# A change to a kernel

A Trainium2 kernel in Tile for eight cores. Each change is traced through the code before it is run; then its result is given, and at the end why.

## The inputs

From the reference program:

~~~python
D_MODEL = 1024
BATCH = 1
SEQ = 1024
DEPTH = 2
N_META = 16
HEAD_DIM = 64
N_HEADS = D_MODEL // HEAD_DIM
N_A_LAYERS = DEPTH // 2
N_B_LAYERS = DEPTH - N_A_LAYERS
DECAY_LORA = 64
ICLR_LORA = 64
VRES_LORA = 32
Q_BLOCK = 128
NORM_EPS = 1e-6
GN_EPS = 64e-5
A_IN_WIDTH = 4 * D_MODEL + DECAY_LORA + ICLR_LORA
kernel_name = "yoco_rwkv7_fox_hybrid"
_drawn_inputs = setup_float32
def setup_float32(seed: int = 0) -> dict:
    key = jax.random.key(0)
    ks = iter(jax.random.split(key, 40))
    D, H, NA, NB = D_MODEL, N_HEADS, N_A_LAYERS, N_B_LAYERS
    def nrm(shape, scale):
        return scale * jax.random.normal(next(ks), shape, jnp.float32)
    def unif(shape):
        return jax.random.uniform(next(ks), shape, jnp.float32, 0.05, 0.95)
    return {
        "x": nrm((BATCH, SEQ, D), 1.0),
        "meta_tokens": nrm((N_META, D), 1.0),
        "a_norm": 1.0 + nrm((NA, D), 0.1),
        "a_w_in": nrm((NA, D, A_IN_WIDTH), D ** -0.5),
        "a_shift_mu": unif((NA, A_IN_WIDTH)),
        "a_vres_down": nrm((NA - 1, D, VRES_LORA), D ** -0.5),
        "a_vres_mu": unif((NA - 1, VRES_LORA)),
        "a_vres_up": nrm((NA - 1, VRES_LORA, D), VRES_LORA ** -0.5),
        "a_vres_bias": 0.5 + nrm((NA - 1, D), 0.1),
        "a_decay_up": nrm((NA, DECAY_LORA, D), 0.5 * DECAY_LORA ** -0.5),
        "a_decay_bias": -0.5 + nrm((NA, D), 0.5),
        "a_iclr_up": nrm((NA, ICLR_LORA, D), ICLR_LORA ** -0.5),
        "a_iclr_bias": nrm((NA, D), 0.1),
        "a_k_k": 0.85 + nrm((NA, D), 0.05),
        "a_k_a": 1.0 + nrm((NA, D), 0.05),
        "a_r_k": nrm((NA, D), 0.1),
        "a_gn_w": 1.0 + nrm((NA, D), 0.1),
        "a_gn_b": nrm((NA, D), 0.02),
        "a_w_out": nrm((NA, D, D), 0.5 * D ** -0.5),
        "kv_norm": 1.0 + nrm((D,), 0.1),
        "kv_w": nrm((D, 2 * D + H), D ** -0.5),
        "kv_f_bias": 3.0 + nrm((H,), 0.5),
        "k_norm": 1.0 + nrm((HEAD_DIM,), 0.1),
        "b_norm": 1.0 + nrm((NB, D), 0.1),
        "b_w_in": nrm((NB, D, 2 * D), D ** -0.5),
        "b_q_norm": 1.0 + nrm((NB, HEAD_DIM), 0.1),
        "b_w_out": nrm((NB, D, D), 0.5 * D ** -0.5),
    }
def setup_float32(seed=0):
    import zlib
    import numpy as np
    out = dict(_drawn_inputs(seed))
    spreads = {}
    factors = {'meta_tokens': 3.75,
     'a_decay_up': 3.6,
     'a_iclr_bias': 5.31,
     'a_k_k': 8.0,
     'a_k_a': 4.152,
     'a_gn_b': 8.0,
     'kv_norm': 4.775,
     'kv_f_bias': 2.835,
     'k_norm': 8.0,
     'b_norm': 4.862,
     'b_q_norm': 7.581}
    for name, (base, spread) in spreads.items():
        noise = np.random.default_rng([zlib.crc32(name.encode()), seed]).standard_normal(out[name].shape)
        drawn = base * np.exp(spread * noise) if base else spread * noise
        out[name] = __import__('jax').numpy.asarray(drawn.astype(out[name].dtype))
    for name, factor in factors.items():
        out[name] = (out[name] * factor).astype(out[name].dtype)
    return out
def setup_inputs():
    return {k: jnp.asarray(v).astype(jnp.bfloat16) for k, v in setup_float32(0).items()}
~~~

## The kernel

This version passes the check below. Parts that the changes do not touch are left out, as marked.

~~~python
import contextlib
import numpy as np
import ml_dtypes
import concourse.bass as bass
from concourse import mybir
F32, BF, FH = mybir.dt.float32, mybir.dt.bfloat16, mybir.dt.float16
ACT = mybir.ActivationFunctionType
OP = mybir.AluOpType
X = mybir.AxisListType.X
C8 = ("core_a", "core_b", "hbm")
GROUPS = [list(range(8))]
CW = 0.6065306597126334
DBG = None
def input_shard_spec():
    s = {}
    for n in ("a_decay_up", "a_iclr_up"):
        s[n] = (None, None, C8)
    for n in ("a_decay_bias", "a_iclr_bias", "a_k_k", "a_k_a", "a_r_k", "a_gn_w", "a_gn_b"):
        s[n] = (None, C8)
    s["kv_f_bias"] = (C8,)
    return s
def _consts():
    i = np.arange(128)
    eye = np.eye(128)
    bd = (i[:, None] // 64 == i[None, :] // 64).astype(np.float64)
    lt = (i[:, None] < i[None, :]).astype(np.float64)
    le = (i[:, None] <= i[None, :]).astype(np.float64)
# ... lines 28 to 32 left out
    sel[np.arange(96), np.arange(96) + 2] = 1.0
    neg_m = np.where(i[:, None] >= 16, -1e30, 0.0) + np.zeros((128, 128))
    sw = np.zeros((128, 2))
    sw[0, 1] = sw[1, 0] = 1.0
    cb = np.concatenate([eye, bd, neg_s, neg_t, sel, bd2, neg_m], 1).astype(ml_dtypes.bfloat16)
    ch = np.concatenate([eye, lt, le, bd / 64, np.ones((128, 1))], 1).astype(np.float16)
    cf = np.concatenate([le, np.ones((128, 128)), eye, sw], 1).astype(np.float32)
    return cb, ch, cf
def kernel(tc, ins, outs):
    nc = tc.nc
    T, V, S, G, SP = nc.tensor, nc.vector, nc.scalar, nc.gpsimd, nc.sync
    pid_sp = nc.sync.partition_id()
    pid_act = nc.scalar.partition_id()
    cb_np, ch_np, cf_np = _consts()
    cbd = nc.inline_tensor(cb_np, name="cbd")
    chd = nc.inline_tensor(ch_np, name="chd")
    cfd = nc.inline_tensor(cf_np, name="cfd")
    es = contextlib.ExitStack()
    with es:
        _build(tc, ins, outs, es, nc, T, V, S, G, SP, pid_sp, pid_act, cbd, chd, cfd)
def _build(tc, ins, outs, es, nc, T, V, S, G, SP, pid_sp, pid_act, cbd, chd, cfd):
    cp = es.enter_context(tc.sbuf_pool(name="cp", bufs=1))
    pp = es.enter_context(tc.psum_pool(name="pp", bufs=2))
    def slot(tag):
        return lambda shape, dt=F32: pp.tile(shape, dt, name=tag, tag=tag)
    pj_ = slot("psj")
    US = [slot(f"u{i}") for i in range(3)]
    ps = US[0]
    cb = cp.tile([128, 740], BF, name="cb")
    ch = cp.tile([128, 513], FH, name="ch")
    cf = cp.tile([128, 386], F32, name="cf")
    eyeB, maskbd, negS, negT = (cb[:, 128 * i:128 * i + 128] for i in range(4))
    selA, bd2 = cb[:, 512:610], cb[:, 610:612]
    eyeH = ch[:, 0:128]
    mask2 = ch[:, 128:384].rearrange("p (a b) -> p a b", b=128)
    bd64 = ch[:, 384:512]
    onesH = ch[:, 512:513]
    triF, onesF, eyeF, swF = cf[:, 0:128], cf[:, 128:256], cf[:, 256:384], cf[0:2, 384:386]
    negM = cb[:, 612:740]
    bp = es.enter_context(tc.sbuf_pool(name="bp", bufs=1, reuse_waits="tile"))
    scp = es.enter_context(tc.sbuf_pool(name="scp", bufs=1, reuse_waits="tile"))
    up = es.enter_context(tc.sbuf_pool(name="up", bufs=2, reuse_waits="tile"))
    esA = contextlib.ExitStack()
    wp = esA.enter_context(tc.sbuf_pool(name="wp", bufs=1, reuse_waits="tile"))
    ep = esA.enter_context(tc.sbuf_pool(name="ep", bufs=2, reuse_waits="tile"))
    xt = wp.tile([128, 1024], BF, name="xt")
    mt = wp.tile([2, 1024], BF, name="mt")
    gr = cp.tile([8, 128], BF, name="gr")
    SP.dma_start(out=xt[:], in_=ins["x"][0, bass.ds(pid_sp * 128, 128), :])
    SP.dma_start(out=ch[:, 0:128], in_=chd[:, 0:128])
    SP.dma_start(out=mt[:], in_=ins["meta_tokens"][bass.ds(pid_sp * 2, 2), :])
    SP.dma_start(out=gr[:], in_=ins["a_norm"][0].rearrange("(k p) -> k p", p=128))
    wA = wp.tile([128, 8, 640], BF, name="wA")
    win = ins["a_w_in"][0].rearrange("(k p) n -> p k n", p=128)
    SP.dma_start(out=wA[:, :, 512:640], in_=win[:, :, 4096:4224])
    for i in (1, 0):
        SP.dma_start(out=wA[:, :, i * 128:(i + 1) * 128], in_=win[:, :, bass.ds(pid_sp * 128 + i * 1024, 128)])
    nhalf = cp.tile([128, 8], F32, name="nhalf")
    V.memset(nhalf[:], -0.5)
    epsc = cp.tile([128, 1], F32, name="epsc")
    V.memset(epsc[:], 1e-6)
    ss = wp.tile([128, 4], F32, name="ss")
    V.memset(ss[:], 1.0)
    junk = wp.tile([128, 1024], BF, name="junk")
    xn = wp.tile([128, 1024], FH, name="xn")
    mn = wp.tile([2, 1024], FH, name="mn")
    xh = wp.tile([128, 8, 130], FH, name="xh")
    xg_ = wp.tile([128, 8, 8, 130], FH, name="xg_")
# ... lines 101 to 107 left out
    gA = cp.tile([128, 8], F32, name="gA")
    pvg = ps([128, 8])
    eyeBx = cp.tile([8, 8], BF, name="eyeBx")
# ... lines 111 to 113 left out
    pt = [ps([128, 4, 128], FH) for _ in range(2)]
# ... lines 115 to 121 left out
    V.tensor_tensor(xh[:, :, 0:2], ptm[:], gA[:].unsqueeze(2).broadcast_to([128, 8, 2]), OP.mult)
    def exch(dst, src, **kw):
        with tc.collective(replica_groups=GROUPS, shared_outs=[dst], sems=1) as cc:
            inc = cc.remote_dma_broadcast_einops(dst, src, remote_sem=cc.sems[0], **kw)
            cc.wait_inc(cc.sems[0], inc, acquire=[dst])
# ... lines 127 to 129 left out
    VR = 30
    vrow = cp.tile([VR, 128], BF, name="vrow")
    mu = ins["a_shift_mu"][0]
    VN = {nm: i for i, nm in enumerate(("mur", "muk", "muv", "muz", "muw", "a_decay_bias", "a_iclr_bias", "a_k_k", "a_k_a", "a_r_k", "a_gn_w", "a_gn_b", "k_norm", "b_q_norm"))}
    G.dma_start(out=vrow[0:4, :], in_=mu[0:4096].rearrange("(i c) -> i c", i=4)[:, pid_g_ds])
    G.dma_start(out=vrow[4:5, :], in_=mu[4096:4224].unsqueeze(0))
    lora_b = wp.tile([128, 128], BF, name="lora_b")
    SP.dma_start(out=lora_b[0:64, :], in_=ins["a_decay_up"][0])
    SP.dma_start(out=lora_b[64:128, :], in_=ins["a_iclr_up"][0])
    for nm in ("a_decay_bias", "a_iclr_bias", "a_k_k", "a_k_a", "a_r_k", "a_gn_w", "a_gn_b"):
        G.dma_start(out=vrow[VN[nm]:VN[nm] + 1, :], in_=ins[nm][0].unsqueeze(0))
    for nm in ("k_norm", "b_q_norm"):
        src = ins[nm] if nm == "k_norm" else ins[nm][0]
        G.dma_start(out=vrow[VN[nm]:VN[nm] + 1, :].rearrange("o (a b) -> o a b", a=2), in_=src[:].unsqueeze(0).unsqueeze(0).broadcast_to([1, 2, 64]))
    gK, gB = 14, 22
    for base, ap in ((gK, ins["kv_norm"]), (gB, ins["b_norm"][0])):
        G.dma_start(out=vrow[base:base + 8, :], in_=ap[:].rearrange("(k p) -> k p", p=128))
    SP.dma_start(out=cb[:], in_=cbd[:])
    SP.dma_start(out=ch[:, 128:513], in_=chd[:, 128:513])
    gwr = cp.tile([128, 128], BF, name="gwr")
    G.dma_start(out=gwr[:], in_=ins["a_gn_w"][0].unsqueeze(0).broadcast_to([128, 128]))
    fbb = cp.tile([128, 2], BF, name="fbb")
    G.dma_start(out=fbb[:], in_=ins["kv_f_bias"][:].unsqueeze(0).broadcast_to([128, 2]))
    V.tensor_copy(wA[:, 0, 256:257], xh[:, 7, 129:130])
    for i in (2, 3):
        SP.dma_start(out=wA[:, :, i * 128:(i + 1) * 128], in_=win[:, :, bass.ds(pid_sp * 128 + i * 1024, 128)])
    NP = 1152
    rst = scp.tile([128, 272], F32, name="rst")
# ... lines 158 to 160 left out
    tmu = [wp.tile([128, 1041], FH, name=f"tmu{i}") for i in range(5)]
    for i in range(5):
        G.memset(tmu[i][:, 0:1], 0.0)
    vec = cp.tile([128, VR], F32, name="vec")
# ... lines 165 to 167 left out
    lora = wp.tile([128, 128], FH, name="lora")
    V.tensor_copy(lora[:], lora_b[:])
    fb = cp.tile([128, 2], F32, name="fb")
    for h in range(2):
        V.tensor_copy(fb[:, h:h + 1], fbb[:, 1 - h:2 - h])
    gwb = scp.tile([128, 128], FH, name="gwb")
    V.tensor_copy(gwb[:], gwr[:])
    def v_(nm):
        return vec[:, VN[nm]:VN[nm] + 1]
    dv = cp.tile([128, 24], F32, name="dv")
# ... lines 178 to 186 left out
    bd2r = cp.tile([128, 2], FH, name="bd2r")
# ... lines 188 to 190 left out
    EARLY_ACT = []
    def order(later, earlier):
        tc.add_manual_dep(later.ins, earlier.ins.name, mybir.DependencyInfo(mybir.DependencyClass.NoSync, mybir.DependencyReason.DATA), reason="activation table order")
    sh = [scp.tile([128, NP], FH, name=f"sh{i}") for i in range(4)]
    rT, kT, vT, zT = sh
    ar = scp.tile([128, 9, 2, 128], BF, name="ar")
    bt = scp.tile([128, NP], BF, name="bt")
    kt = scp.tile([128, NP], BF, name="kt")
    sz = scp.tile([128, NP], FH, name="sz")
    rn2 = scp.tile([128, 9, 2], F32, name="rn2")
    bon = scp.tile([128, 9, 2], F32, name="bon")
    scn = scp.tile([128, 9], F32, name="scn")
    mids = scp.tile([128, 10], F32, name="mids")
    ends = scp.tile([128, 9], F32, name="ends")
    V.memset(mids[:], 0.0)
    chunks = [(112, 384), (384, 640), (640, 896), (896, 1152)]
    def chunk_gen(ci):
        ps = pj_
# ... lines 209 to 215 left out
        wl = ep.tile([128, 272], FH, name="wl")
        def proj(blk):
            pj = pj_([128, 272])
            for k in range(8):
                ws = wA[:, k, blk * 128:(blk + 1) * 128]
                T.matmul(pj[:, off:n], ws, xg_[:, 2 * ci:2 * ci + 2, k, 2:130], start=(k == 0), stop=(k == 7))
            for k in range(8 if ci == 0 else 0):
                T.matmul(pj[:, 0:16], wA[:, k, blk * 128:(blk + 1) * 128], xg_[:, :, k, 0:2], start=(k == 0), stop=(k == 7))
            S.activation(tmu[blk][:, 1 + t0:1 + t1], pj[:, :n], ACT.Copy, scale=mus[blk])
            PJ[blk] = pj
        def shift(blk):
            dst = wl[:, :n] if blk == 4 else sh[blk][:, a0:a1]
            V.scalar_tensor_tensor(dst, PJ[blk][:, :n], omus[blk], tmu[blk][:, t0:t1], OP.mult, OP.add)
        PJ = {}
# ... lines 230 to 242 left out
        lw = ep.tile([128, 272], F32, name="lw")
        EARLY_ACT.append(S.activation(lw[:, :n], pu[:, :n], ACT.Tanh, bias=dv[:, 6:7], scale=0.5))
        tha = ep.tile([128, 272], FH, name="tha")
# ... lines 246 to 250 left out
        cl = ep.tile([128, 272], F32, name="cl")
# ... lines 252 to 258 left out
        cx = ep.tile([128, 272], F32, name="cx")
        G.tensor_tensor(cx[:, :n], cl[:, :n], lw[:, :n], OP.subtract)
        fa = ep.tile([128, 272], FH, name="fa")
        G.tensor_scalar(fa[:, :n], tha[:, :n], dv[:, 8:9], dv[:, 9:10], OP.mult, OP.add)
        na = ep.tile([128, 272], FH, name="na")
# ... lines 264 to 267 left out
        E = ep.tile([128, 272], F32, name="E")
        Ei = ep.tile([128, 272], F32, name="Ei")
        Ex = ep.tile([128, 272], F32, name="Ex")
        kc, rc, vc, zc = kT[:, a0:a1], rT[:, a0:a1], vT[:, a0:a1], zT[:, a0:a1]
        S.activation(Ei[:, :n], cl[:, :n], ACT.Exp, scale=-1.0)
        S.activation(E[:, :n], cl[:, :n], ACT.Exp)
        kp = ep.tile([128, 272], FH, name="kp")
        G.tensor_tensor(kp[:, :n], kc, fa[:, :n], OP.mult)
        nb = ep.tile([128, 272], FH, name="nb")
# ... lines 277 to 281 left out
        sq = ep.tile([128, 272], BF, name="sq")
# ... lines 283 to 292 left out
        rk = ep.tile([128, 272], FH, name="rk")
# ... lines 294 to 306 left out
        thz = ep.tile([128, 272], FH, name="thz")
        EARLY_ACT.append(S.activation(thz[:, :n], zc, ACT.Tanh))
        V.scalar_tensor_tensor(sz[:, a0:a1], thz[:, :n], 1.0, zc, OP.add, OP.mult)
    READY = [0]
    def cends(sl):
        t9 = ep.tile([128, 4], F32, name="t9b")
        m = sl.stop - sl.start
        G.tensor_tensor(t9[:, :m], ends[:, sl], mids[:, sl.start + 1:sl.stop + 1], OP.add)
        S.activation(scn[:, sl], t9[:, :m], ACT.Exp)
        READY[0] = sl.stop
    oTA = bp.tile([128, 8, 98], FH, name="oTA")
    oTB = bp.tile([128, 8, 32], FH, name="oTB")
    St = {}
    def unit_gen(u):
        ps, z_ = US[u % 3], str(u % 3)
        n = 16 if u == 0 else 128
        c0 = 128 - n
        sl = slice(u * 128 + c0, (u + 1) * 128)
        xy = up.tile([128, 2, 3, 128], BF, name="xy0"+z_)
        xy0 = xy
        gm = up.tile([128, 2, 2, 128], FH, name="gm"+z_)
# ... lines 328 to 341 left out
        vtok = up.tile([128, 128], FH, name="vtok"+z_)
        S.copy(vtok[:n, :], ptv[:n, :])
        Rr = up.tile([128, 2, 128], BF, name="Rr0"+z_)
        S.copy(Rr[:n, 0, :], ptb[:n, 0, :])
        tok = up.tile([128, 2, 128], BF, name="tok"+z_)
        V.tensor_tensor(tok[:n, 0, :].rearrange("p (h i) -> p h i", h=2), ptb[:n, 1, :].rearrange("p (h i) -> p h i", h=2), rn2[:n, u, :].unsqueeze(2).broadcast_to([n, 2, 64]), OP.mult)
        S.copy(tok[:n, 1, :], ptb[:n, 2, :])
        vb = up.tile([128, 128], FH, name="vb"+z_)
# ... lines 350 to 355 left out
        pav = ps([128, 128])
        for h in range(2):
            T.matmul(pav[:n, 64 * h:64 * h + 64], gm[:n, h, 0, :n], vtok[:n, 64 * h:64 * h + 64], start=True, stop=True)
        V.tensor_copy(Rr[:n, 1, :], pav[:n, :])
        yield
        lev = 0
        while (1 << lev) < n:
            px = None
            if (2 << lev) < n:
# ... lines 365 to 370 left out
                xn_ = up.tile([128, 2, 2, 128], BF, name="xy"+z_, bufs=3)
# ... lines 372 to 376 left out
            onact = lev in (1, 4)
# ... lines 378 to 383 left out
            R2 = up.tile([128, 2, 128], BF, name="Rr"+z_, bufs=3)
# ... lines 385 to 395 left out
        GT = up.tile([128, 128], BF, name="GT"+z_)
        S.copy(GT[:, :n], pgt[:, :n])
        if 0 < u < 8:
# ... lines 399 to 401 left out
            MT = up.tile([128, 128], BF, name="MT"+z_)
# ... lines 403 to 406 left out
        if u < 8:
# ... lines 408 to 412 left out
            Sn = up.tile([128, 128], BF, name="Sbd", bufs=3)
            V.scalar_tensor_tensor(Sn[:], pS[:], scn[:, u:u + 1], maskbd, OP.mult, OP.mult)
            St[u] = Sn
        py = ps([128, 128])
# ... lines 417 to 422 left out
        st6 = up.tile([128, 2, 6], F32, name="st6"+z_)
        mv = up.tile([128, 2, 2], F32, name="mv"+z_)
# ... lines 425 to 428 left out
        rs = up.tile([128, 2, 2], F32, name="rs"+z_)
# ... lines 430 to 435 left out
        yn = up.tile([128, 128], FH, name="yn"+z_)
# ... lines 437 to 440 left out
        yn2 = up.tile([128, 128], FH, name="yn2"+z_)
# ... lines 442 to 462 left out
    wo = bp.tile([128, 8, 1024], BF, name="wo")
    xo = [bp.tile([128, 1024], BF, name=f"xo{i}") for i in range(2)]
    w2r = bp.tile([128, 8, 514], BF, name="w2r")
    w2 = bp.tile([128, 8, 514], FH, name="w2")
    wk, wv, wf, wq, wz = w2[:, :, 0:128], w2[:, :, 128:256], w2[:, :, 256:258], w2[:, :, 258:386], w2[:, :, 386:514]
    def late_loads():
        for i in range(2):
            G.memset(xo[i][:], 0.0)
        V.tensor_copy(wo[:, 0, 0:1], kt[:, 383:384])
        V.tensor_copy(w2r[:, 0, 0:1], kt[:, 383:384])
        SP.dma_start(out=wo[:], in_=ins["a_w_out"][0].rearrange("(k p) n -> p k n", p=128))
        SP.dma_start(out=xo[0][0:96, :], in_=ins["x"][0, bass.ds(pid_sp * 96, 96), :])
        SP.dma_start(out=xo[0][96:98, :], in_=ins["meta_tokens"][bass.ds(pid_sp * 2, 2), :])
        SP.dma_start(out=xo[1][0:32, :], in_=ins["x"][0, bass.ds(pid_sp * 32 + 768, 32), :])
        kvw = ins["kv_w"].rearrange("(k p) n -> p k n", p=128)
        bwi = ins["b_w_in"][0].rearrange("(k p) n -> p k n", p=128)
        SP.dma_start(out=w2r[:, :, 0:128], in_=kvw[:, :, bass.ds(pid_sp * 128, 128)])
        SP.dma_start(out=w2r[:, :, 128:256], in_=kvw[:, :, bass.ds(pid_sp * 128 + 1024, 128)])
        SP.dma_start(out=w2r[:, :, 256:258], in_=kvw[:, :, bass.ds(pid_sp * 2 + 2048, 2)])
        SP.dma_start(out=w2r[:, :, 258:386], in_=bwi[:, :, bass.ds(pid_sp * 128, 128)])
        SP.dma_start(out=w2r[:, :, 386:514], in_=bwi[:, :, bass.ds(pid_sp * 128 + 1024, 128)])
        SP.dma_start(out=cf[:], in_=cfd[:])
    def late_scale():
        for k in range(8):
            for (c0, c1, v0) in ((0, 258, gK), (258, 514, gB)):
                V.tensor_scalar(w2[:, k, c0:c1], w2r[:, k, c0:c1], vec[:, v0 + k:v0 + k + 1], None, OP.mult)
            yield
    WO_ = (98, 32)
    oR = [bp.tile([128, 8, WO_[i]], FH, name=f"oR{i}") for i in range(2)]
    hT = [bp.tile([128, 8, WO_[i]], FH, name=f"hT{i}") for i in range(2)]
    hsq = [bp.tile([128, 8, WO_[i]], FH, name=f"hsq{i}") for i in range(2)]
    hn = [bp.tile([128, 8, WO_[i]], FH, name=f"hn{i}") for i in range(2)]
    rsc = bp.tile([128, 4], F32, name="rsc")
    rsb = bp.tile([128, 2, 128], F32, name="rsb")
    L = {}
    def ex1(i):
        exch(oR[i][:], (oTA, oTB)[i][:], rearrange="R p S f -> S p R f")
    def h_gen(i):
        w = WO_[i]
        for g in range(2):
            ph = pj_([128, 4, 98])
            for dd in range(4):
                d = 4 * g + dd
                po = ph[:, dd, :w]
                ds_ = slice(d * 128, (d + 1) * 128)
                for k in range(8):
                    T.matmul(po, wo[:, k, ds_], oR[i][:, k, :], start=(k == 0), stop=False, skip_group_check=True)
                T.matmul(po, xo[i][:, ds_], selA if i == 0 else eyeB[:, 0:32], start=False, stop=True, skip_group_check=True)
                if dd == 1:
                    yield
            S.copy(hT[i][:, 4 * g:4 * g + 4, :], ph[:, :, :w])
            V.tensor_tensor(hsq[i][:, 4 * g:4 * g + 4, :], hT[i][:, 4 * g:4 * g + 4, :], hT[i][:, 4 * g:4 * g + 4, :], OP.mult)
            yield
        pss = pj_([128, 512])
        for d in range(8):
            T.matmul(pss[:w, 0:1], hsq[i][:, d, :], onesH[:, 0:1], start=(d == 0), stop=(d == 7), skip_group_check=True)
        V.tensor_scalar(rsc[:w, 2 * i:2 * i + 1], pss[:w, 0:1], 1.0 / 1024, 1e-6, OP.mult, OP.add)
        G.tensor_tensor(rsc[:w, 2 * i:2 * i + 1], rsc[:w, 2 * i:2 * i + 1], nhalf[:w, 0:1], OP.pow)
        V.tensor_copy(rsb[:w, i, :], rsc[:w, 2 * i:2 * i + 1].broadcast_to([w, 128]))
        yield
        prs = pj_([128, 512])
        T.matmul(prs[:, :w], rsb[:w, i, :], eyeF[:w, :w], start=True, stop=True)
        V.tensor_tensor(hn[i][:], hT[i][:], prs[:, :w].unsqueeze(1).broadcast_to([128, 8, w]), OP.mult)
        if DBG:
            DBG(f"hT{i}", hT[i][:])
            DBG(f"hn{i}", hn[i][:])
        yield
    def ex2(i):
        exch(L["hg"][i][:].rearrange("p r k t -> p r (k t)"), hn[i][:].rearrange("p k t -> p (k t)"), repeat="R p f -> S p R f")
    GN = (400, 384, 256)
    def ln_(*a, **k):
        order(S.activation(*a, **k), L["pre"])
    GB = (3, 3, 2)
    def open_c():
        dp = es.enter_context(tc.sbuf_pool(name="dp", bufs=1, reuse_waits="tile"))
        L["d2"] = es.enter_context(tc.sbuf_pool(name="d2", bufs=2, reuse_waits="tile"))
        L["at"] = es.enter_context(tc.sbuf_pool(name="at", bufs=4, reuse_waits="tile"))
        L["hg"] = [dp.tile([128, 8, 8, WO_[i]], FH, name=f"hg{i}") for i in range(2)]
        L["ka"] = [[dp.tile([128, GN[i]], FH, name=f"ka{h}{i}") for i in range(3)] for h in range(2)]
        L["qa"] = [[dp.tile([128, 128 * GB[i]], FH, name=f"qa{h}{i}") for i in range(3)] for h in range(2)]
        L["vt"] = [dp.tile([128, 4, 2, 65], FH, name=f"vt{i}") for i in range(3)]
        L["sz2"] = [dp.tile([128, 384], FH, name=f"sz2{i}") for i in range(3)]
        L["fl"] = [dp.tile([128, 4, 2], F32, name=f"fl{i}") for i in range(3)]
        L["nlf"] = [dp.tile([128, 4, 2], F32, name=f"nlf{i}") for i in range(3)]
        L["acc"] = dp.tile([128, 13, 2], F32, name="acc")
        L["gT"] = [dp.tile([128, 768 - 512 * i], FH, name=f"gT{i}") for i in range(2)]
        L["gR"] = [dp.tile([128, 8, 96 - 64 * i], FH, name=f"gR{i}") for i in range(2)]
        L["orow"] = [dp.tile([96 - 64 * i, 1024], BF, name=f"orow{i}") for i in range(2)]
        L["oall"] = [wo[0:96, :, :], wo[96:128, :, :]]
        L["wo2"] = dp.tile([128, 8, 1024], BF, name="wo2")
        L["mc"] = [dp.tile([128, 2, 64], FH, name=f"mc{i}") for i in range(8)]
        L["ca"] = [dp.tile([128, 4, 2, 64], FH, name=f"ca{i}") for i in range(3)]
        SP.dma_start(out=L["wo2"][:], in_=ins["b_w_out"][0].rearrange("(k p) n -> p k n", p=128))
        pre = S.preload_act_table_set("natural_log_exp_and_others")
        for a in EARLY_ACT:
            order(pre, a)
        L["pre"] = pre
    def init_c():
        for i in range(3):
            for h in range(2):
                oh = slice(64 - 64 * h, 128 - 64 * h)
                o0 = 64 - 64 * h
                G.memset(L["ka"][h][i][oh, :], 0.0)
                G.memset(L["qa"][h][i][oh, :], 0.0)
                G.memset(L["qa"][h][i][o0:o0 + 2, :], 64.0)
                yield
            if i == 0:
                G.memset(L["vt"][0][:, 0, :, :], 0.0)
                G.memset(L["vt"][0][:16, 0, :, 64:65], 1.0)
                G.memset(L["vt"][0][:, 1:4, :, 64:65], 1.0)
            else:
                G.memset(L["vt"][i][:, :, :, 64:65], 1.0)
            G.memset(L["fl"][i][:], 1e4)
            G.memset(L["ca"][i][:], 0.0)
            G.memset(L["ca"][i][:, :, :, 2:4], 64.0)
            yield
        G.memset(L["acc"][:, 0, :], 0.0)
        for m in L["mc"]:
            G.memset(m[:], 0.0)
            G.memset(m[:, :, 0:2], 64.0)
        yield
    def c_gen(i):
        ps = US[2]
        d2, hg = L["d2"], L["hg"][i // 2]
        ka, qa = [L["ka"][h][i] for h in range(2)], [L["qa"][h][i] for h in range(2)]
        vt, sz2, fl, nlf, ca, acc = L["vt"][i], L["sz2"][i], L["fl"][i], L["nlf"][i], L["ca"][i], L["acc"]
        m0 = 2 if i < 2 else 0
        mm = 16 if i == 0 else 0
        nb_ = GB[i]
        nq = 128 * nb_
        n = nq + mm
        own = slice(4 * i, 4 * i + 4) if i < 2 else slice(0, 8)
        T0 = 0 if mm else 1
        def proj(w, meta=True, mp=128):
            pj = pj_([128, 512])
            o = mm if meta else 0
            for k in range(8):
                T.matmul(pj[:mp, o:o + nq], w[:, k, :], hg[:, own, k, m0:], start=(k == 0), stop=(k == 7))
            for k in range(8 if o else 0):
                T.matmul(pj[:mp, 0:o], w[:, k, :], hg[:, :, k, 0:2], start=(k == 0), stop=(k == 7))
            return pj
        def sq_(pj, m):
            sq = d2.tile([128, 400], FH, name="sqn")
            S.activation(sq[:, :m], pj[:, :m], ACT.Square)
            return sq
        def rn_(sq, m):
            pn = ps([128, 512])
            T.matmul(pn[:, :m], bd64, sq[:, :m], start=True, stop=True)
            rn = d2.tile([128, 400], F32, name="rnn")
            ln_(rn[:, :m], pn[:, :m], ACT.Ln, bias=epsc[:])
            S.activation(rn[:, :m], rn[:, :m], ACT.Exp, scale=-0.5)
            return rn
        def app(pj, rn, m, gcol, dests):
            for h in range(2):
                hs = slice(64 * h, 64 * h + 64)
                V.scalar_tensor_tensor(dests[h][hs, :m], pj[hs, :m], gcol[hs, :], rn[hs, :m], OP.mult, OP.mult)
        pf = proj(wf, mp=2)
        fr = d2.tile([2, 400], F32, name="fr")
        S.copy(fr[:, :n], pf[:2, :n])
# ... lines 622 to 636 left out
        fab = d2.tile([128, 4, 2], F32, name="fab")
# ... lines 638 to 649 left out
        vch = d2.tile([128, 400], FH, name="vch")
# ... lines 651 to 661 left out
        th = d2.tile([128, 384], F32, name="thz2")
# ... lines 663 to 676 left out
        pt = ps([128, 512])
# ... lines 678 to 690 left out
        yield
    def grp(j):
        return (j // 3, j % 3) if j < 6 else (2, j - 6)
    def attn_gen(b):
        ps = US[b % 2]
        at = L["at"]
        gi, bb = grp(b)
        qs = slice(128 * bb, 128 * bb + 128)
        qa = [L["qa"][h][gi] for h in range(2)]
        mx = at.tile([128, 2, 4], F32, name="mx")
        np_ = gi + 1
        for h in range(2):
            for j in range(np_):
                kw = GN[j] if j < gi else (16 if j == 0 else 0) + 128 * (bb + 1)
                pS = ps([128, 512])
                T.matmul(pS[:, :kw], qa[h][:, qs], L["ka"][h][j][:, 0:kw], start=True, stop=(j < gi), skip_group_check=True)
                if j == gi:
                    T.matmul(pS[:, kw - 128:kw], eyeB, negS, start=False, stop=True, skip_group_check=True)
                V.reduce_max(mx[:, 1 - h, j:j + 1], pS[:, :kw], axis=X)
            yield
        if np_ > 1:
            V.reduce_max(mx[:, :, 3], mx[:, :, 0:np_], axis=X)
        m = mx[:, :, 3] if np_ > 1 else mx[:, :, 0]
        mc = L["mc"][b]
        V.tensor_scalar(mc[:, :, 2], m, -1.0 / 64, None, OP.mult)
        V.scalar_tensor_tensor(mc[:, :, 3], m, -1.0 / 64, mc[:, :, 2], OP.mult, OP.subtract)
        yield
        pm = ps([128, 128])
        T.matmul(pm[:], mc[:].rearrange("p a b -> p (a b)"), eyeH, start=True, stop=True)
        for h in range(2):
            o0 = 64 - 64 * h
            (S.copy if h else V.tensor_copy)(qa[h][o0:o0 + 32, qs], pm[o0:o0 + 32, :])
        yield
        ao = at.tile([128, 128], FH, name="ao")
        Ps = []
        for h in range(2):
            P = at.tile([128, 9, 128], FH, name="P", bufs=4)
            Ps.append(P)
            for j0 in range(0, b + 2, 4):
                j1 = min(b + 2, j0 + 4)
                pt = ps([128, 4, 128])
                for j in range(j0, j1):
# ... lines 733 to 735 left out
                    T.matmul(pt[:, j - j0, :], L["ka"][h][gj][:, kc:kc + 128], qa[h][:, qs], start=True, stop=mask is None, skip_group_check=True)
# ... lines 737 to 739 left out
            yield
        po = ps([128, 2, 65])
        for h in range(2):
            T.matmul(po[:, h, :], Ps[h][:, 0, :], L["vt"][0][:, 0, h, :], start=True, stop=False, skip_group_check=True)
            for j in range(b + 1):
                gj, jj = grp(j)
                T.matmul(po[:, h, :], Ps[h][:, 1 + j, :], L["vt"][gj][:, 1 + jj, h, :], start=False, stop=(j == b), skip_group_check=True)
        rl = at.tile([128, 2], F32, name="rl")
        V.reciprocal(rl[:], po[:, :, 64])
        V.tensor_tensor(ao[:].rearrange("p (h i) -> p h i", h=2), po[:, :, 0:64], rl[:].unsqueeze(2).broadcast_to([128, 2, 64]), OP.mult)
        yield
# ... lines 751 to 754 left out
        yield
    def ex3(i):
        if DBG:
            DBG(f"gT{i}", L["gT"][i][:])
        exch(L["gR"][i][:], L["gT"][i][:].rearrange("p (r t) -> p r t", r=8), rearrange="R p S f -> S p R f")
    def fin_gen(i):
        m0 = 2 - 2 * i
        w = 96 - 64 * i
        for j in range(2):
            pf = pj_([128, 512])
            js = slice(512 * j, 512 * j + 512)
            for k in range(8):
                T.matmul(pf[:w, :], L["gR"][i][:, k, :], L["wo2"][:, k, js], start=(k == 0), stop=False, skip_group_check=True)
            for d in range(4):
                T.matmul(pf[:w, 128 * d:128 * d + 128], hT[i][:, 4 * j + d, m0:m0 + w], eyeH, start=False, stop=(d == 3), skip_group_check=True)
            (V.tensor_copy if j else S.copy)(L["orow"][i][:, js], pf[:w, :])
            yield
    def ex4(i):
        w = 96 - 64 * i
        exch(L["oall"][i], L["orow"][i][:], repeat="R p f -> S p R f")
        SP.dma_start(out=outs[0][0][768 * i:768 * i + 8 * w, :].rearrange("(r p) f -> p r f", p=w), in_=L["oall"][i])
    def step(g):
        try:
            next(g)
            return True
        except StopIteration:
            return False
    def drain(g):
        while step(g):
            pass
    def rounds(k):
        for _ in range(k):
            yield
    CD = set()
    def par(*gens):
        gens = list(gens)
        while gens:
            for g in list(gens):
                if not step(g):
                    gens.remove(g)
    def seq(*fs):
        for f in fs:
            r = f()
            if r is not None:
                yield from r
    drain(chunk_gen(0))
    cends(slice(0, 2))
    late_loads()
    drain(chunk_gen(1))
    cends(slice(2, 4))
    par(unit_gen(0), unit_gen(1), unit_gen(2), chunk_gen(2))
    cends(slice(4, 6))
    par(unit_gen(3), unit_gen(4), chunk_gen(3), late_scale())
    cends(slice(6, 8))
    esA.close()
    open_c()
    par(unit_gen(5), unit_gen(6), unit_gen(7), init_c())
    ex1(0)
    par(unit_gen(8), h_gen(0))
    ex2(0)
    ex1(1)
    drain(h_gen(1))
    ex2(1)
    drain(c_gen(0))
    par(c_gen(1), seq(lambda: attn_gen(0), lambda: attn_gen(2)), attn_gen(1))
    par(seq(lambda: attn_gen(3), lambda: attn_gen(5)), attn_gen(4))
    ex3(0)
    drain(c_gen(2))
    par(attn_gen(6), attn_gen(7), fin_gen(0))
    ex4(0)
# ... lines 825 to 828 left out
~~~

## The check

Each version is built for the chip and then run in the instruction-level simulator with its race detector on. The run must end, and the outputs must be finite and agree with the reference within bounds. A version can fail by a data race, a semaphore race, a deadlock, NaN or inf, wrong values, a read of memory that it has not written, or a refusal by the build. The simulator fills memory that was never written with NaN and refuses most reads of bytes that still belong to an earlier tile. Tile gives a tile its slot at its first write; tiles of one tag take their slots in the order in which the code first writes them, while other ready work may be reordered; a deadlock over slots is found when the kernel is built.

## Change 1, to the kernel above

~~~diff
--- before.py
+++ after.py
@@ -32,10 +32,10 @@
     sel[96, 0] = sel[97, 1] = 1.0
     sel[np.arange(96), np.arange(96) + 2] = 1.0
     neg_m = np.where(i[:, None] >= 16, -1e30, 0.0) + np.zeros((128, 128))
-    sw = np.zeros((128, 2))
-    sw[0, 1] = sw[1, 0] = 1.0
+    sw = np.zeros((128, 16))
+    sw[np.arange(16), np.arange(16) ^ 1] = 1.0
     cb = np.concatenate([eye, bd, neg_s, neg_t, sel, bd2, neg_m], 1).astype(ml_dtypes.bfloat16)
-    ch = np.concatenate([eye, lt, le, bd / 64, np.ones((128, 1))], 1).astype(np.float16)
+    ch = np.concatenate([eye, lt, le, bd / 64, np.ones((128, 128))], 1).astype(np.float16)
     cf = np.concatenate([le, np.ones((128, 128)), eye, sw], 1).astype(np.float32)
     return cb, ch, cf
 def kernel(tc, ins, outs):
@@ -59,15 +59,16 @@
     US = [slot(f"u{i}") for i in range(3)]
     ps = US[0]
     cb = cp.tile([128, 740], BF, name="cb")
-    ch = cp.tile([128, 513], FH, name="ch")
-    cf = cp.tile([128, 386], F32, name="cf")
+    ch = cp.tile([128, 640], FH, name="ch")
+    cf = cp.tile([128, 384], F32, name="cf")
+    swF = cp.tile([16, 2], F32, name="swF")
     eyeB, maskbd, negS, negT = (cb[:, 128 * i:128 * i + 128] for i in range(4))
     selA, bd2 = cb[:, 512:610], cb[:, 610:612]
     eyeH = ch[:, 0:128]
     mask2 = ch[:, 128:384].rearrange("p (a b) -> p a b", b=128)
     bd64 = ch[:, 384:512]
-    onesH = ch[:, 512:513]
-    triF, onesF, eyeF, swF = cf[:, 0:128], cf[:, 128:256], cf[:, 256:384], cf[0:2, 384:386]
+    onesH = ch[:, 512:640]
+    triF, onesF = cf[:, 0:128], cf[:, 128:256]
     negM = cb[:, 612:740]
     bp = es.enter_context(tc.sbuf_pool(name="bp", bufs=1, reuse_waits="tile"))
     scp = es.enter_context(tc.sbuf_pool(name="scp", bufs=1, reuse_waits="tile"))
@@ -145,7 +146,7 @@
     for base, ap in ((gK, ins["kv_norm"]), (gB, ins["b_norm"][0])):
         G.dma_start(out=vrow[base:base + 8, :], in_=ap[:].rearrange("(k p) -> k p", p=128))
     SP.dma_start(out=cb[:], in_=cbd[:])
-    SP.dma_start(out=ch[:, 128:513], in_=chd[:, 128:513])
+    SP.dma_start(out=ch[:, 128:640], in_=chd[:, 128:640])
     gwr = cp.tile([128, 128], BF, name="gwr")
     G.dma_start(out=gwr[:], in_=ins["a_gn_w"][0].unsqueeze(0).broadcast_to([128, 128]))
     fbb = cp.tile([128, 2], BF, name="fbb")
@@ -191,6 +192,8 @@
     EARLY_ACT = []
     def order(later, earlier):
         tc.add_manual_dep(later.ins, earlier.ins.name, mybir.DependencyInfo(mybir.DependencyClass.NoSync, mybir.DependencyReason.DATA), reason="activation table order")
+    def ln_(*a, **k):
+        order(S.activation(*a, **k), L["pre"])
     sh = [scp.tile([128, NP], FH, name=f"sh{i}") for i in range(4)]
     rT, kT, vT, zT = sh
     ar = scp.tile([128, 9, 2, 128], BF, name="ar")
@@ -356,7 +359,7 @@
         pav = ps([128, 128])
         for h in range(2):
             T.matmul(pav[:n, 64 * h:64 * h + 64], gm[:n, h, 0, :n], vtok[:n, 64 * h:64 * h + 64], start=True, stop=True)
-        V.tensor_copy(Rr[:n, 1, :], pav[:n, :])
+        S.copy(Rr[:n, 1, :], pav[:n, :])
         yield
         lev = 0
         while (1 << lev) < n:
@@ -374,7 +377,7 @@
                 else:
                     S.copy(xn_[:n, :, :, :n], px[:n, :, :, :n])
             pr = ps([128, 2, 128])
-            onact = lev in (1, 4)
+            onact = lev in (2, 5, 6)
             if onact:
                 T.matmul(pr[:n], eyeB[:n, :n], Rr[:n], start=True, stop=False, skip_group_check=True)
             for h in range(2):
@@ -462,9 +465,9 @@
                 V.scalar_tensor_tensor(dst, pin, v_("a_gn_b"), zin, OP.add, OP.mult)
     wo = bp.tile([128, 8, 1024], BF, name="wo")
     xo = [bp.tile([128, 1024], BF, name=f"xo{i}") for i in range(2)]
-    w2r = bp.tile([128, 8, 514], BF, name="w2r")
-    w2 = bp.tile([128, 8, 514], FH, name="w2")
-    wk, wv, wf, wq, wz = w2[:, :, 0:128], w2[:, :, 128:256], w2[:, :, 256:258], w2[:, :, 258:386], w2[:, :, 386:514]
+    w2r = bp.tile([128, 8, 528], BF, name="w2r")
+    w2 = bp.tile([128, 8, 528], FH, name="w2")
+    wk, wv, wf, wq, wz = w2[:, :, 0:128], w2[:, :, 128:256], w2[:, :, 256:272], w2[:, :, 272:400], w2[:, :, 400:528]
     def late_loads():
         for i in range(2):
             G.memset(xo[i][:], 0.0)
@@ -478,23 +481,25 @@
         bwi = ins["b_w_in"][0].rearrange("(k p) n -> p k n", p=128)
         SP.dma_start(out=w2r[:, :, 0:128], in_=kvw[:, :, bass.ds(pid_sp * 128, 128)])
         SP.dma_start(out=w2r[:, :, 128:256], in_=kvw[:, :, bass.ds(pid_sp * 128 + 1024, 128)])
-        SP.dma_start(out=w2r[:, :, 256:258], in_=kvw[:, :, bass.ds(pid_sp * 2 + 2048, 2)])
-        SP.dma_start(out=w2r[:, :, 258:386], in_=bwi[:, :, bass.ds(pid_sp * 128, 128)])
-        SP.dma_start(out=w2r[:, :, 386:514], in_=bwi[:, :, bass.ds(pid_sp * 128 + 1024, 128)])
-        SP.dma_start(out=cf[:], in_=cfd[:])
+        SP.dma_start(out=w2r[:, :, 256:272], in_=kvw[:, :, 2048:2064])
+        SP.dma_start(out=w2r[:, :, 272:400], in_=bwi[:, :, bass.ds(pid_sp * 128, 128)])
+        SP.dma_start(out=w2r[:, :, 400:528], in_=bwi[:, :, bass.ds(pid_sp * 128 + 1024, 128)])
+        SP.dma_start(out=cf[:], in_=cfd[:, 0:384])
+        SP.dma_start(out=swF[:], in_=cfd[0:16, bass.ds(pid_sp * 2 + 384, 2)])
     def late_scale():
         for k in range(8):
-            for (c0, c1, v0) in ((0, 258, gK), (258, 514, gB)):
+            for (c0, c1, v0) in ((0, 272, gK), (272, 528, gB)):
                 V.tensor_scalar(w2[:, k, c0:c1], w2r[:, k, c0:c1], vec[:, v0 + k:v0 + k + 1], None, OP.mult)
             yield
     WO_ = (98, 32)
     oR = [bp.tile([128, 8, WO_[i]], FH, name=f"oR{i}") for i in range(2)]
     hT = [bp.tile([128, 8, WO_[i]], FH, name=f"hT{i}") for i in range(2)]
     hsq = [bp.tile([128, 8, WO_[i]], FH, name=f"hsq{i}") for i in range(2)]
-    hn = [bp.tile([128, 8, WO_[i]], FH, name=f"hn{i}") for i in range(2)]
-    rsc = bp.tile([128, 4], F32, name="rsc")
-    rsb = bp.tile([128, 2, 128], F32, name="rsb")
+    hn = [bp.tile([128, 10, WO_[i]], FH, name=f"hn{i}") for i in range(2)]
     L = {}
+    def init_h():
+        for i in range(2):
+            G.memset(hn[i][:, 8:10, :], 0.0)
     def ex1(i):
         exch(oR[i][:], (oTA, oTB)[i][:], rearrange="R p S f -> S p R f")
     def h_gen(i):
@@ -513,31 +518,30 @@
             S.copy(hT[i][:, 4 * g:4 * g + 4, :], ph[:, :, :w])
             V.tensor_tensor(hsq[i][:, 4 * g:4 * g + 4, :], hT[i][:, 4 * g:4 * g + 4, :], hT[i][:, 4 * g:4 * g + 4, :], OP.mult)
             yield
-        pss = pj_([128, 512])
+        pss = pj_([128, 128])
         for d in range(8):
-            T.matmul(pss[:w, 0:1], hsq[i][:, d, :], onesH[:, 0:1], start=(d == 0), stop=(d == 7), skip_group_check=True)
-        V.tensor_scalar(rsc[:w, 2 * i:2 * i + 1], pss[:w, 0:1], 1.0 / 1024, 1e-6, OP.mult, OP.add)
-        G.tensor_tensor(rsc[:w, 2 * i:2 * i + 1], rsc[:w, 2 * i:2 * i + 1], nhalf[:w, 0:1], OP.pow)
-        V.tensor_copy(rsb[:w, i, :], rsc[:w, 2 * i:2 * i + 1].broadcast_to([w, 128]))
-        yield
-        prs = pj_([128, 512])
-        T.matmul(prs[:, :w], rsb[:w, i, :], eyeF[:w, :w], start=True, stop=True)
-        V.tensor_tensor(hn[i][:], hT[i][:], prs[:, :w].unsqueeze(1).broadcast_to([128, 8, w]), OP.mult)
-        if DBG:
-            DBG(f"hT{i}", hT[i][:])
-            DBG(f"hn{i}", hn[i][:])
+            T.matmul(pss[:, :w], onesH, hsq[i][:, d, :], start=(d == 0), stop=(d == 7))
+        rsd = bp.tile([128, 98], F32, name="rsd", bufs=2)
+        ln_(rsd[:, :w], pss[:, :w], ACT.Ln, scale=1.0 / 1024, bias=epsc[:])
+        S.activation(rsd[:, :w], rsd[:, :w], ACT.Exp, scale=-0.5)
+        for g in range(2):
+            V.tensor_tensor(hn[i][:, 4 * g:4 * g + 4, :], hT[i][:, 4 * g:4 * g + 4, :], rsd[:, :w].unsqueeze(1).broadcast_to([128, 4, w]), OP.mult)
+        yield
+        pf = pj_([128, 128])
+        for k in range(8):
+            T.matmul(pf[:16, :w], wf[:, k, :], hn[i][:, k, :], start=(k == 0), stop=(k == 7))
+        V.tensor_copy(hn[i][0:16, 8, :], pf[:16, :w])
+        V.tensor_tensor(hn[i][0:16, 9, :], pf[:16, :w], hn[i][0:16, 8, :], OP.subtract)
         yield
     def ex2(i):
         exch(L["hg"][i][:].rearrange("p r k t -> p r (k t)"), hn[i][:].rearrange("p k t -> p (k t)"), repeat="R p f -> S p R f")
     GN = (400, 384, 256)
-    def ln_(*a, **k):
-        order(S.activation(*a, **k), L["pre"])
     GB = (3, 3, 2)
     def open_c():
         dp = es.enter_context(tc.sbuf_pool(name="dp", bufs=1, reuse_waits="tile"))
         L["d2"] = es.enter_context(tc.sbuf_pool(name="d2", bufs=2, reuse_waits="tile"))
         L["at"] = es.enter_context(tc.sbuf_pool(name="at", bufs=4, reuse_waits="tile"))
-        L["hg"] = [dp.tile([128, 8, 8, WO_[i]], FH, name=f"hg{i}") for i in range(2)]
+        L["hg"] = [dp.tile([128, 8, 10, WO_[i]], FH, name=f"hg{i}") for i in range(2)]
         L["ka"] = [[dp.tile([128, GN[i]], FH, name=f"ka{h}{i}") for i in range(3)] for h in range(2)]
         L["qa"] = [[dp.tile([128, 128 * GB[i]], FH, name=f"qa{h}{i}") for i in range(3)] for h in range(2)]
         L["vt"] = [dp.tile([128, 4, 2, 65], FH, name=f"vt{i}") for i in range(3)]
@@ -550,7 +554,7 @@
         L["orow"] = [dp.tile([96 - 64 * i, 1024], BF, name=f"orow{i}") for i in range(2)]
         L["oall"] = [wo[0:96, :, :], wo[96:128, :, :]]
         L["wo2"] = dp.tile([128, 8, 1024], BF, name="wo2")
-        L["mc"] = [dp.tile([128, 2, 64], FH, name=f"mc{i}") for i in range(8)]
+        L["mc"] = [dp.tile([128, 128], FH, name=f"mc{i}") for i in range(8)]
         L["ca"] = [dp.tile([128, 4, 2, 64], FH, name=f"ca{i}") for i in range(3)]
         SP.dma_start(out=L["wo2"][:], in_=ins["b_w_out"][0].rearrange("(k p) n -> p k n", p=128))
         pre = S.preload_act_table_set("natural_log_exp_and_others")
@@ -562,9 +566,9 @@
             for h in range(2):
                 oh = slice(64 - 64 * h, 128 - 64 * h)
                 o0 = 64 - 64 * h
-                G.memset(L["ka"][h][i][oh, :], 0.0)
-                G.memset(L["qa"][h][i][oh, :], 0.0)
-                G.memset(L["qa"][h][i][o0:o0 + 2, :], 64.0)
+                V.memset(L["ka"][h][i][oh, :], 0.0)
+                V.memset(L["qa"][h][i][oh, :], 0.0)
+                V.memset(L["qa"][h][i][o0:o0 + 2, :], 64.0)
                 yield
             if i == 0:
                 G.memset(L["vt"][0][:, 0, :, :], 0.0)
@@ -577,9 +581,9 @@
             G.memset(L["ca"][i][:, :, :, 2:4], 64.0)
             yield
         G.memset(L["acc"][:, 0, :], 0.0)
-        for m in L["mc"]:
+        for i, m in enumerate(L["mc"]):
             G.memset(m[:], 0.0)
-            G.memset(m[:, :, 0:2], 64.0)
+            G.memset(m[:, 64 - 64 * (i % 2):66 - 64 * (i % 2)], 64.0)
         yield
     def c_gen(i):
         ps = US[2]
@@ -597,7 +601,7 @@
             pj = pj_([128, 512])
             o = mm if meta else 0
             for k in range(8):
-                T.matmul(pj[:mp, o:o + nq], w[:, k, :], hg[:, own, k, m0:], start=(k == 0), stop=(k == 7))
+                T.matmul(pj[:mp, o:o + nq], w[:, k, :], hg[:, own, k, m0:WO_[i // 2]], start=(k == 0), stop=(k == 7))
             for k in range(8 if o else 0):
                 T.matmul(pj[:mp, 0:o], w[:, k, :], hg[:, :, k, 0:2], start=(k == 0), stop=(k == 7))
             return pj
@@ -616,9 +620,10 @@
             for h in range(2):
                 hs = slice(64 * h, 64 * h + 64)
                 V.scalar_tensor_tensor(dests[h][hs, :m], pj[hs, :m], gcol[hs, :], rn[hs, :m], OP.mult, OP.mult)
-        pf = proj(wf, mp=2)
-        fr = d2.tile([2, 400], F32, name="fr")
-        S.copy(fr[:, :n], pf[:2, :n])
+        fr = d2.tile([16, 400], F32, name="fr")
+        V.tensor_tensor(fr[:, mm:n].rearrange("p (r t) -> p r t", r=own.stop - own.start), hg[0:16, own, 8, m0:], hg[0:16, own, 9, m0:], OP.add)
+        if mm:
+            V.tensor_tensor(fr[:, 0:16].rearrange("p (r t) -> p r t", r=8), hg[0:16, :, 8, 0:2], hg[0:16, :, 9, 0:2], OP.add)
         pk = proj(wk)
         sqk = sq_(pk, n)
         yield
@@ -691,41 +696,36 @@
         yield
     def grp(j):
         return (j // 3, j % 3) if j < 6 else (2, j - 6)
-    def attn_gen(b):
-        ps = US[b % 2]
+    def attn_gen(b, tag):
+        ps = US[tag]
         at = L["at"]
         gi, bb = grp(b)
         qs = slice(128 * bb, 128 * bb + 128)
-        qa = [L["qa"][h][gi] for h in range(2)]
-        mx = at.tile([128, 2, 4], F32, name="mx")
         np_ = gi + 1
-        for h in range(2):
+        ao = at.tile([128, 128], FH, name="ao", bufs=2)
+        def head(h):
+            qa = L["qa"][h][gi]
+            o0 = 64 - 64 * h
+            mx = at.tile([128, 4], F32, name="mx")
             for j in range(np_):
                 kw = GN[j] if j < gi else (16 if j == 0 else 0) + 128 * (bb + 1)
                 pS = ps([128, 512])
-                T.matmul(pS[:, :kw], qa[h][:, qs], L["ka"][h][j][:, 0:kw], start=True, stop=(j < gi), skip_group_check=True)
+                T.matmul(pS[:, :kw], qa[:, qs], L["ka"][h][j][:, 0:kw], start=True, stop=(j < gi), skip_group_check=True)
                 if j == gi:
                     T.matmul(pS[:, kw - 128:kw], eyeB, negS, start=False, stop=True, skip_group_check=True)
-                V.reduce_max(mx[:, 1 - h, j:j + 1], pS[:, :kw], axis=X)
-            yield
-        if np_ > 1:
-            V.reduce_max(mx[:, :, 3], mx[:, :, 0:np_], axis=X)
-        m = mx[:, :, 3] if np_ > 1 else mx[:, :, 0]
-        mc = L["mc"][b]
-        V.tensor_scalar(mc[:, :, 2], m, -1.0 / 64, None, OP.mult)
-        V.scalar_tensor_tensor(mc[:, :, 3], m, -1.0 / 64, mc[:, :, 2], OP.mult, OP.subtract)
-        yield
-        pm = ps([128, 128])
-        T.matmul(pm[:], mc[:].rearrange("p a b -> p (a b)"), eyeH, start=True, stop=True)
-        for h in range(2):
-            o0 = 64 - 64 * h
-            (S.copy if h else V.tensor_copy)(qa[h][o0:o0 + 32, qs], pm[o0:o0 + 32, :])
-        yield
-        ao = at.tile([128, 128], FH, name="ao")
-        Ps = []
-        for h in range(2):
-            P = at.tile([128, 9, 128], FH, name="P", bufs=4)
-            Ps.append(P)
+                V.reduce_max(mx[:, j:j + 1], pS[:, :kw], axis=X)
+                yield
+            if np_ > 1:
+                V.reduce_max(mx[:, 3:4], mx[:, 0:np_], axis=X)
+            m = mx[:, 3:4] if np_ > 1 else mx[:, 0:1]
+            mc = L["mc"][2 * (b % 4) + h]
+            V.tensor_scalar(mc[:, o0 + 2:o0 + 3], m, -1.0 / 64, None, OP.mult)
+            V.scalar_tensor_tensor(mc[:, o0 + 3:o0 + 4], m, -1.0 / 64, mc[:, o0 + 2:o0 + 3], OP.mult, OP.subtract)
+            pm = ps([128, 128])
+            T.matmul(pm[:], mc[:], eyeH, start=True, stop=True)
+            (S.copy if b % 2 else V.tensor_copy)(qa[o0:o0 + 32, qs], pm[o0:o0 + 32, :])
+            yield
+            P = at.tile([128, 9, 128], FH, name="P", bufs=5)
             for j0 in range(0, b + 2, 4):
                 j1 = min(b + 2, j0 + 4)
                 pt = ps([128, 4, 128])
@@ -733,25 +733,34 @@
                     gj, jj = grp(max(j - 1, 0))
                     kc = (16 if gj == 0 and j > 0 else 0) + 128 * jj
                     mask = negT if j == b + 1 else negM if b == 0 else None
-                    T.matmul(pt[:, j - j0, :], L["ka"][h][gj][:, kc:kc + 128], qa[h][:, qs], start=True, stop=mask is None, skip_group_check=True)
+                    T.matmul(pt[:, j - j0, :], L["ka"][h][gj][:, kc:kc + 128], qa[:, qs], start=True, stop=mask is None, skip_group_check=True)
                     if mask is not None:
                         T.matmul(pt[:, j - j0, :], eyeB, mask, start=False, stop=True, skip_group_check=True)
                 S.activation(P[:, j0:j1, :], pt[:, :j1 - j0, :], ACT.Exp)
-            yield
-        po = ps([128, 2, 65])
-        for h in range(2):
-            T.matmul(po[:, h, :], Ps[h][:, 0, :], L["vt"][0][:, 0, h, :], start=True, stop=False, skip_group_check=True)
+                yield
+            po = ps([128, 65])
+            T.matmul(po[:], P[:, 0, :], L["vt"][0][:, 0, h, :], start=True, stop=False)
             for j in range(b + 1):
                 gj, jj = grp(j)
-                T.matmul(po[:, h, :], Ps[h][:, 1 + j, :], L["vt"][gj][:, 1 + jj, h, :], start=False, stop=(j == b), skip_group_check=True)
-        rl = at.tile([128, 2], F32, name="rl")
-        V.reciprocal(rl[:], po[:, :, 64])
-        V.tensor_tensor(ao[:].rearrange("p (h i) -> p h i", h=2), po[:, :, 0:64], rl[:].unsqueeze(2).broadcast_to([128, 2, 64]), OP.mult)
-        yield
+                T.matmul(po[:], P[:, 1 + j, :], L["vt"][gj][:, 1 + jj, h, :], start=False, stop=(j == b))
+            rl = at.tile([128, 1], F32, name="rl")
+            V.reciprocal(rl[:], po[:, 64:65])
+            if h:
+                S.activation(ao[:, 64:128], po[:, 0:64], ACT.Copy, scale=rl[:])
+            else:
+                V.tensor_scalar(ao[:, 0:64], po[:, 0:64], rl[:], None, OP.mult)
+            yield
+        hs_ = [head(0), head(1)]
+        while hs_:
+            for g in list(hs_):
+                if not step(g):
+                    hs_.remove(g)
+            yield
         ptt = ps([128, 128], FH)
         T.transpose(ptt[:], ao[:], eyeH)
         dst = L["gT"][0][:, 128 * b:128 * b + 128] if b < 6 else L["gT"][1][:, 128 * (b - 6):128 * (b - 5)]
         V.tensor_tensor(dst, ptt[:], L["sz2"][gi][:, qs], OP.mult)
+        AD.add(b)
         yield
     def ex3(i):
         if DBG:
@@ -797,31 +806,76 @@
             r = f()
             if r is not None:
                 yield from r
-    drain(chunk_gen(0))
-    cends(slice(0, 2))
-    late_loads()
-    drain(chunk_gen(1))
-    cends(slice(2, 4))
-    par(unit_gen(0), unit_gen(1), unit_gen(2), chunk_gen(2))
-    cends(slice(4, 6))
-    par(unit_gen(3), unit_gen(4), chunk_gen(3), late_scale())
-    cends(slice(6, 8))
-    esA.close()
-    open_c()
-    par(unit_gen(5), unit_gen(6), unit_gen(7), init_c())
-    ex1(0)
-    par(unit_gen(8), h_gen(0))
-    ex2(0)
-    ex1(1)
-    drain(h_gen(1))
-    ex2(1)
-    drain(c_gen(0))
-    par(c_gen(1), seq(lambda: attn_gen(0), lambda: attn_gen(2)), attn_gen(1))
-    par(seq(lambda: attn_gen(3), lambda: attn_gen(5)), attn_gen(4))
-    ex3(0)
-    drain(c_gen(2))
-    par(attn_gen(6), attn_gen(7), fin_gen(0))
-    ex4(0)
+    AD = set()
+    UD = set()
+    def unit_stream(k):
+        for u in range(k, 9, 3):
+            while u >= avail[0]:
+                yield
+            if since[0] < 4:
+                while since[0] < 4:
+                    yield
+            since[0] = 0
+            yield from unit_gen(u)
+            UD.add(u)
+    def chunk_stream():
+        for ci in range(4):
+            yield from chunk_gen(ci)
+            cends(slice([0, 2, 4, 6][ci], [2, 4, 6, 8][ci]))
+            avail[0] = [3, 5, 7, 9][ci]
+            if ci == 0:
+                late_loads()
+            if ci == 2:
+                init_h()
+                yield from late_scale()
+        esA.close()
+        open_c()
+    def late_stream():
+        while not all(u in UD for u in range(7)) or "pre" not in L:
+            yield
+        ex1(0)
+        yield from init_c()
+        yield from h_gen(0)
+        ex2(0)
+        LD.add(0)
+    def crit_stream():
+        while 8 not in UD:
+            yield
+        ex1(1)
+        while 0 not in LD:
+            yield
+        yield from h_gen(1)
+        ex2(1)
+        LD.add(1)
+    def c_stream():
+        while 0 not in LD:
+            yield
+        yield from c_gen(0)
+        yield from c_gen(1)
+        while 1 not in LD:
+            yield
+        yield from c_gen(2)
+    def a_stream(blocks, tag):
+        for b in blocks:
+            while grp(b)[0] not in CD or 8 not in UD:
+                yield
+            yield from attn_gen(b, tag)
+    def f_stream():
+        while not all(b in AD for b in range(6)):
+            yield
+        ex3(0)
+        yield from fin_gen(0)
+        ex4(0)
+    LD = set()
+    avail = [0]
+    since = [9]
+    streams = [chunk_stream(), unit_stream(0), unit_stream(1), unit_stream(2), late_stream(), crit_stream(), c_stream(),
+               a_stream((0, 2, 4, 6), 0), a_stream((1, 3, 5, 7), 1), f_stream()]
+    while streams:
+        since[0] += 1
+        for g in list(streams):
+            if not step(g):
+                streams.remove(g)
     ex3(1)
     drain(fin_gen(1))
     ex4(1)
~~~

### Trace

1. The hunks, in the diff's order.
   - `sw` grows to [128,16]; the ones in `ch` grow to 128 columns.
   - `ch` is 640 wide, `cf` 384, `swF` becomes its own [16,2] tile, `onesH` is [128,128], and the name `eyeF` goes.
   - The `ch` load is widened, and `ln_` is defined earlier.
   - In the units, one copy moves to ScalarE and `onact` becomes `(2, 5, 6)`.
   - `w2r`/`w2` are 528 wide with a 16-column `wf`; `swF` is loaded at a per-core offset.
   - `hn` and `hg` get 10 planes; `rsc`/`rsb` go, `rsd` and `init_h` arrive.
   - `h_gen` normalises with Ln/Exp and computes the forget logits.
   - `mc` is one tile per (b%4, h); some memsets move to VectorE.
   - `fr` is built from `hg` planes 8 and 9.
   - `attn_gen` is split into two head generators.
   - The schedule becomes ten round-robin streams.

2. Constants. `cf_np` has 128+128+128+16 = 400 columns, of which `cfd[:, 0:384]` goes to `cf`. `swF` takes rows 0:16 and columns 384+2·pid and the next. Column 2·pid has its one in row 2·pid+1, and column 2·pid+1 in row 2·pid. For pid 7 the last column is 399, in range. This is the old two-head swap applied to global heads. `ch` is 5·128 = 640, covered by loads 0:128 and 128:640.

3. Do unseen lines still use `eyeF`, or use `swF` in a form that only an AP allows? The only printed use of `eyeF` was in `h_gen` and is removed. The consumer of `fr` and `swF` is in the left-out part of `c_gen`, so its form is not known. A contraction over 16 partitions of `fr` and `swF` gives the same two columns.

4. Weights. `kv_w` is absent from `input_shard_spec`, so columns 2048:2064 exist, 2·1024+16 = 2064. The pieces are 0:128, 128:256, 256:272, 272:400 and 400:528, and `late_scale` multiplies 0:272 by `gK` and 272:528 by `gB`. Every column of `w2` is written.

5. `h_gen` norm. `pss[:, :w]` sums `hsq` over eight k with a 128×128 stationary of ones, so each partition holds the token's sum. Ln with scale 1/1024 and bias 1e-6, then Exp with −0.5, is the former power. `ln_` needs `L["pre"]`; could it be missing? `late_stream` waits for `"pre" not in L` to clear, and `crit_stream` waits for `LD` 0. The key exists in both calls.

6. The activation table. `pre` follows `EARLY_ACT`, whose Tanh entries come from chunks, all traced before `open_c()`. `cends` uses Exp, and the Trainium skill states that `natural_log_exp_and_others` holds exp and ln, so an Exp after `pre` is served too. Copies are filler in every set.

7. Planes 8 and 9. `init_h` zeroes `hn[i][:, 8:10, :]` on all partitions after chunk 2, before any `h_gen`. Then plane 8 is fp16 of `pf[:16,:w]` and plane 9 the remainder; that instruction has one PSUM input and one SBUF input, which is legal for VectorE. `ex2` sends 10·98 or 10·32 elements into `hg` of the same shape, so no part is unwritten.

8. `fr` shapes. i=0: `fr[:, 16:400]` as 4×96 against `hg[0:16, 0:4, 8, 2:]`, 4×96, plus 8×2 for the meta columns. i=1: 4×96 from `own` 4:8. i=2: 8×32 = 256. Both SBUF inputs start at partition 0.

9. `mc`. Index 2·(b%4)+h has parity h, so the constant 64 sits at columns 64−64h and the next, which are `o0` and `o0+1`. Columns `o0+2` and `o0+3` get −m/64 and its remainder. `pm` transposes them and rows `o0:o0+32` go to `qa`. Previously row block 1−h held the same values. Blocks b and b+4 share a tile; Tile orders that reuse.

10. Slots in `attn_gen`. Does a head hold a PSUM tile over a yield while needing another of its tag? Each `pS`, `pm`, `pt` and `po` is written and consumed between two yields, so no. `mx` and `rl` (4 slots), `P` (5) and `ao` (2) face at most four heads and two blocks. Block 7: `np_` is 3, so `mx` columns 0..2 are written and column 3 is the maximum. `po` is one group with `start` only on the first matmul.

11. `psj` is now shared by `c_gen`, `h_gen(1)` and `fin_gen(0)`. `h_gen` keeps `ph` over a yield, but releases it without another `psj` tile; `fin_gen` likewise. If `c_gen` keeps one projection and needs a second, the other slot is freed by a holder that asks for nothing. No cycle shows in the printed lines. `u2` could be shared by unit 8 and `c_gen(0)` only if unit 8 outlasts `init_c` (10 yields) and `h_gen(0)` (7).

12. Unit order. `avail` goes 3, 5, 7, 9. Unit 2 may start before `cends(slice(2, 4))`, yet reads `scn[:, 2:3]`. Is it held back? `cends` sets `READY[0]`, whose reader would be in the left-out part of `unit_gen`; it is not printed. Without a guard, unit 2 starts 8 rounds after unit 0 and still has seven levels to run, so chunk 1 may well be done. At `avail` 7 stream 0 is stepped before stream 2, so unit 6 could precede unit 5 only if unit 3 had already ended; the yield counts are not visible.

13. `a_stream` waits on `CD`, created in the passing code but filled in no printed line; the fill would be in `c_gen`. `AD`, `UD` and `LD` are filled in printed lines.

14. Exchange hazards. `ex1(0)` waits for units 0–6, that is 16 meta rows and 6·128 = 768 tokens, all of `oTA`. `ex1(1)` waits for 8; unit 7 starts before it and feeds it state. `ex4(0)` overwrites `wo[0:96]`, which `h_gen(1)` reads. `h_gen(1)` takes about seven rounds from `8 in UD` and `LD` 0, while six attention blocks need many more, so its reads precede the write in program order.

15. Space. `hg` grows by 3136+1024 bytes, `P` by 2304, `hn` by 392+128 and `w2r`/`w2` by 224 each, against 1040 freed. The total cannot be formed from the printed lines, but the large `wp` area is closed before `dp` opens.

16. Unit arithmetic. `onact` at 2, 5, 6 uses the same identity-accumulate branch as levels 1 and 4. Unit 0 has levels 0..3 and meets it at 2. Moving the `Rr` copy to ScalarE reads PSUM legally.

17. Weighing. No printed line shows a certain fault. The remaining doubts are unseen guards (`READY`, `CD`, the `swF` use). The riskiest new access is `hg[0:16, own, 8, m0:]`, closed by `init_h` together with `V.tensor_copy(hn[i][0:16, 8, :], pf[:16, :w])` before `ex2`. A pass is expected.

Verdict before the run: it passes the check (chance of passing: 74 in 100).

### Result

The version passed the check.

## Why change 1 passed

A near version produced NaN or inf:

~~~text
concourse.bass_interp.WorkerFailure: Worker process crashed during simulation: 1 (exit code 1), 2 (exit code 1), 3 (exit code 1), 5 (exit code 1), 6 (exit code 1), 7 (exit code 1), 8 (exit code 1)
Worker 1 raised bass_rust.NonfiniteError: hn0_278 has 36 nan elements, 0.02869897959183674%
(The other workers' errors are in this exception's `raised`, and on stderr.)
~~~

From that version to this one:

~~~diff
--- before.py
+++ after.py
@@ -531,5 +531,6 @@
         for k in range(8):
             T.matmul(pf[:16, :w], wf[:, k, :], hn[i][:, k, :], start=(k == 0), stop=(k == 7))
-        V.tensor_copy(hn[i][0:16, 8:10, :].rearrange("p a t -> p (a t)").bitcast(F32), pf[:16, :w])
+        V.tensor_copy(hn[i][0:16, 8, :], pf[:16, :w])
+        V.tensor_tensor(hn[i][0:16, 9, :], pf[:16, :w], hn[i][0:16, 8, :], OP.subtract)
         yield
     def ex2(i):
@@ -597,8 +598,4 @@
         own = slice(4 * i, 4 * i + 4) if i < 2 else slice(0, 8)
         T0 = 0 if mm else 1
-        def FG(o, a, b=None):
-            w_ = WO_[i // 2]
-            v = hg[0:16, :, 8:10, :].rearrange("p r a t -> p r (a t)").bitcast(F32)
-            return v[:, o, a:b if b else w_]
         def proj(w, meta=True, mp=128):
             pj = pj_([128, 512])
@@ -625,7 +622,7 @@
                 V.scalar_tensor_tensor(dests[h][hs, :m], pj[hs, :m], gcol[hs, :], rn[hs, :m], OP.mult, OP.mult)
         fr = d2.tile([16, 400], F32, name="fr")
-        S.copy(fr[:, mm:n].rearrange("p (r t) -> p r t", r=own.stop - own.start), FG(own, m0))
+        V.tensor_tensor(fr[:, mm:n].rearrange("p (r t) -> p r t", r=own.stop - own.start), hg[0:16, own, 8, m0:], hg[0:16, own, 9, m0:], OP.add)
         if mm:
-            S.copy(fr[:, 0:16].rearrange("p (r t) -> p r t", r=8), FG(slice(0, 8), 0, 2))
+            V.tensor_tensor(fr[:, 0:16].rearrange("p (r t) -> p r t", r=8), hg[0:16, :, 8, 0:2], hg[0:16, :, 9, 0:2], OP.add)
         pk = proj(wk)
         sqk = sq_(pk, n)
~~~

The most exposed place is the new pair of planes carrying the forget logits through the exchange. `hn` is an fp16 tile, and `ex2` pushes all 10 planes as fp16. `V.tensor_copy(hn[i][0:16, 8, :], pf[:16, :w])` stores the rounded logit and the next line stores the remainder, so both planes hold ordinary fp16 numbers; `fr` adds them back. Ranges fit: the logits are far below the fp16 maximum. `init_h` zeroes the other partitions.

The near version wrote fp32 words into the same two planes through `.bitcast(F32)` and read them back through `FG`. Its message names `hn0_278` with 36 NaN elements, 0.028699 %. Since 128·10·98 = 125440 and 36/125440 gives that figure, the check counted the whole fp16 tile. The 16·98 = 1568 logits leave 1568 low halves, which are arbitrary mantissa bits; an all-ones fp16 exponent with a nonzero fraction reads as NaN. About 1568/32 = 49 would be expected by chance. High halves cannot do so at these magnitudes. The message does not name the reading instruction; likely it is in `ex2`.

What the chip does with the bitcast was not run.

The trace in hindsight. Step 7 decided it: it describes the two typed writes and the zeroing, though it asks about unwritten bytes, not about how the bits read as fp16.

Step 11 is false in "`h_gen(0)` (7)": two yields for each of two `g`, one after the norm and one at the end make 6. `init_c`'s 10 is right. Its "`fin_gen` likewise" is false as well: `fin_gen` copies `pf` out before its yield and holds no `psj` tile over one. That only strengthens the step's conclusion.

Step 15's sums are incomplete. `rsd` adds 2·392 = 784 bytes and `ch` adds 254, while `ao` with two slots in place of four frees 512 more, so 1040 is not all that is freed.

Steps 3, 11, 12, 13 and 15 leaned on left-out lines: the use of `swF`, `c_gen`'s use of `psj`, the guard for `scn`, the filling of `CD`, the space total. Step 14 assumed unit 7 ends before `ex1(1)`, from yields not printed. The pass settles these for the build and the simulator; the chip was not run.

To carry over. When a change carries wider values through a narrower float tile and an exchange, check whether each stored element is a finite number in the dtype in which the exchange sends it; a high part plus a remainder is if the values fit that dtype's range, raw bitcast halves need not be.
